# A change to a kernel

A Trainium2 kernel in Tile. Each change is traced through the code before it is run; then its result is given, and at the end why.

## The inputs

From the reference program:

~~~python
D_MODEL = 2048
BATCH = 1
SEQ = 256
DEPTH = 2
N_MIXERS = 4
EPS = 1e-6
CHUNK = 64
RET_HEADS = 8
RET_DK = D_MODEL // RET_HEADS
RET_DV = 2 * RET_DK
RET_IN = 2 * RET_HEADS * RET_DK + 2 * RET_HEADS * RET_DV
ROPE_BASE = 10000.0
CONV_WIDTH = 3
GLA_HEADS = 4
GLA_DK = D_MODEL // 2 // GLA_HEADS
GLA_DV = D_MODEL // GLA_HEADS
GLA_GATE_RANK = 16
GLA_GATE_TAU = 16.0
GLA_IN = 2 * GLA_HEADS * GLA_DK + 2 * GLA_HEADS * GLA_DV + GLA_GATE_RANK
POOL_WINDOWS = (2, 4, 8, 16)
POOL_GROUPS = len(POOL_WINDOWS)
POOL_GROUP = D_MODEL // POOL_GROUPS
D_FF = -(-8 * D_MODEL // (3 * 256)) * 256
N_RET = (DEPTH + 3) // N_MIXERS
N_CONV = (DEPTH + 2) // N_MIXERS
N_GLA = (DEPTH + 1) // N_MIXERS
N_POOL = DEPTH // N_MIXERS
kernel_name = "interleaved_hybrid_ret_conv_gla_pool_adaln"
_drawn_inputs = setup_inputs
def setup_inputs(seed: int = 0) -> dict:
    key = jax.random.key(seed)
    ks = jax.random.split(key, 20)
    D = D_MODEL
    return {
        "x": _normal(ks[0], (BATCH, SEQ, D), 1.0),
        "c": _normal(ks[1], (BATCH, D), 1.0),
        "positions": jnp.broadcast_to(jnp.arange(SEQ, dtype=jnp.int32), (BATCH, SEQ)),
        "w_mod": _normal(ks[2], (DEPTH, D, 6 * D), 0.5 * D ** -0.5),
        "b_mod": _normal(ks[3], (DEPTH, 6 * D), 0.02),
        "norm1_g": 1.0 + _normal(ks[4], (DEPTH, D), 0.02),
        "norm2_g": 1.0 + _normal(ks[5], (DEPTH, D), 0.02),
        "ret_w_in": _normal(ks[6], (N_RET, D, RET_IN), D ** -0.5),
        "ret_w_out": _normal(ks[7], (N_RET, RET_HEADS * RET_DV, D), (RET_HEADS * RET_DV) ** -0.5),
        "conv_w_in": _normal(ks[8], (N_CONV, D, 3 * D), D ** -0.5),
        "conv_w": _normal(ks[9], (N_CONV, CONV_WIDTH, D), CONV_WIDTH ** -0.5),
        "conv_w_out": _normal(ks[10], (N_CONV, D, D), D ** -0.5),
        "gla_w_in": _normal(ks[11], (N_GLA, D, GLA_IN), D ** -0.5),
        "gla_w_gate_up": _normal(ks[12], (N_GLA, GLA_GATE_RANK, GLA_HEADS * GLA_DK), GLA_GATE_RANK ** -0.5),
        "gla_b_gate": _normal(ks[13], (N_GLA, GLA_HEADS * GLA_DK), 0.02),
        "gla_w_out": _normal(ks[14], (N_GLA, GLA_HEADS * GLA_DV, D), (GLA_HEADS * GLA_DV) ** -0.5),
        "pool_w": _normal(ks[15], (N_POOL, POOL_GROUPS, POOL_GROUP, POOL_GROUP), POOL_GROUP ** -0.5),
        "pool_scale": 1.0 + _normal(ks[16], (N_POOL, D), 0.1),
        "ffn_w_in": _normal(ks[17], (DEPTH, D, 2 * D_FF), D ** -0.5),
        "ffn_w_out": _normal(ks[18], (DEPTH, D_FF, D), D_FF ** -0.5),
        "final_g": 1.0 + _normal(ks[19], (D,), 0.02),
    }
def setup_inputs(seed=0):
    import zlib
    import numpy as np
    out = dict(_drawn_inputs(seed))
    spreads = {}
    factors = {'norm1_g': 3.43, 'norm2_g': 6.381, 'final_g': 2.92}
    for name, (base, spread) in spreads.items():
        noise = np.random.default_rng([zlib.crc32(name.encode()), seed]).standard_normal(out[name].shape)
        drawn = base * np.exp(spread * noise) if base else spread * noise
        out[name] = __import__('jax').numpy.asarray(drawn.astype(out[name].dtype))
    for name, factor in factors.items():
        out[name] = (out[name] * factor).astype(out[name].dtype)
    return out
~~~

## The kernel

This version passes the check below. Parts that the changes do not touch are left out, as marked.

~~~python
import math
from contextlib import ExitStack
import numpy as np
import concourse.bass as bass
import concourse.tile as tile
from concourse import mybir
from concourse._compat import with_exitstack
F32 = mybir.dt.float32
F32R = mybir.dt.float32r
I32 = mybir.dt.int32
AF = mybir.ActivationFunctionType
ALU = mybir.AluOpType
PSUM = bass.MemoryType.PSUM
P = 128
D = 2048
S = 256
KT = D // P
DEPTH = 2
EPS = 1e-6
HEADS = 8
DK = 256
DV = 512
DFF = 5632
FT = DFF // P
CONV_W = 3
ROPE_BASE = 10000.0
CHUNK = 2048
HALF = 1024
SPANS = (((0, 1), (0, 2)), ((2, 3), (0, 6)), ((0, 1), (2, 10)), ((2, 3), (6, 12)), ((4,), (0, 16)))
HEAD_ORDER = (4, 0, 2, 1, 5, 3, 6, 7)
ROW_STEPS = (1.4, 2.0)
START_RAWS = 4
LEAD = 6
ROOTS_AT, SPREAD_AT = 1, 3
TAIL_ROWS = 6
IN_SEVEN, OUT_SEVEN, TURNS_AT, BESIDE_CB, BESIDE_SUMS = (3, 5), (2, 4, 6), 2, 40, 48
LAST_TILES = 20, 24
STORE_AT, LOAD_AT = 0, 2
LEAD_RET, LEAD_CONV, LEAD_FFN = 6, 4, 2
AHEAD = 2
MOD_LEAD = 64
MOST = 0.045
MOD_PRIO = -300
STEPS = (8, 8, 20)
RAW_BUFS = 3
PART_BUFS = 4
LEFT, ENDS, EARLIER = 8, 2, 120
Q0, K0, V0, G0 = 0, HEADS * DK, 2 * HEADS * DK, 2 * HEADS * DK + HEADS * DV
SH1, SC1, GT1, SH2, SC2, GT2 = range(6)
class Group:
    def __init__(self, cols, width=P, ks=range(KT)):
        self.items = [c if isinstance(c, tuple) else (c, width) for c in cols]
        self.cols, self.ks = [c for c, _ in self.items], list(ks)
        self.n = sum(w for _, w in self.items) // P
    def blocks(self):
        return [(k, c, w) for k in self.ks for c, w in self.items]
    def uses(self):
        return [(self, k, c, w) for k in self.ks for c, w in self.items]
def ret_in_groups():
    qkg, v = [], []
    for h in range(HEADS):
        q = [Q0 + h * DK + i * P for i in range(2)]
        k = [K0 + h * DK + i * P for i in range(2)]
        qkg.append([q, k, [(G0 + h * DV, DV)]])
        v.append(Group([V0 + h * DV], DV))
    done = [0] * HEADS
    spans = []
    for heads, (a, b) in SPANS:
        assert all(done[h] == a for h in heads)
        for h in heads:
            done[h] = b
        spans.append(Group([c for h in heads for part in qkg[h] for c in part], ks=range(a, b)))
    rest = [[Group(c, ks=range(done[h], KT)) for c in qkg[h]] for h in range(HEADS)]
    return spans, list(zip(rest, v))
def led(cols):
    return [Group(cols[:LEAD])] + [Group([c]) for c in cols[LEAD:]]
def out_groups(parts, tail, lead):
    cols = [c * P for c in range(KT)]
    out = []
    for ks in parts:
        led = cols[:lead]
        out.append([Group(led, ks=ks[:-tail])] + [Group([c], ks=ks[-tail:]) for c in led])
        out[-1] += [Group([c], ks=ks) for c in cols[lead:]]
    return out
def halves(rows):
    n = rows // P // 2
    return [range(n), range(n, 2 * n)]
def head_rows():
    n = DV // P
    ks = [n * h + i for h in HEAD_ORDER for i in range(n)]
    return [ks[: len(ks) // 2], ks[len(ks) // 2 :]]
def conv_in_groups():
    return led([part * D + j * P for j in range(KT) for part in range(3)])
def ffn_in_groups():
    n = FT // 2
    cols = [[part * DFF + j * P for j in range(s * n, (s + 1) * n) for part in range(2)] for s in range(2)]
    return [led(cols[0]), [Group([c]) for c in cols[1]]]
RET_SPANS, RET_HEADS = ret_in_groups()
FIRST_KS = SPANS[0][1][1]
RET_OUT = out_groups(head_rows(), DV // P, LEAD_RET)
CONV_IN = conv_in_groups()
CONV_OUT = out_groups([range(KT)], 1, LEAD_CONV)[0]
FFN_IN = ffn_in_groups()
FFN_OUT = out_groups(halves(DFF), 2, LEAD_FFN)
class Seven:
    n = 2 * DV // P
    def __init__(self, cols, ks):
        self.cols, self.ks = cols, list(ks)
    def blocks(self):
        (a, b), (i, j) = self.cols, self.ks
        return [(i, a, DV), (i, b, DV), (j, b, DV), (j, a, DV)]
    def uses(self):
        return [(self, None, n, DV) for n in ("B22", "B21", "T1", "T3", "B11", "T2", "T4")]
def in_pairs(cols, rows, sevens):
    return [Seven(cols, r) if i in sevens else Group(cols, DV, ks=r) for i, r in rows]
def last_in():
    n, rows = LAST_TILES[0], [(i, [2 * i, 2 * i + 1]) for i in range(KT // 2)]
    cols = [part * DFF + j * P for j in range(n - 4, n) for part in range(2)]
    firsts = [Group(cols[:LEAD])] + [Group([c]) for c in cols[LEAD:]]
    fours = [[*range(0, n - 4, 4)], [*range(n, FT, 4)]]
    return firsts, [[in_pairs([j * P, DFF + j * P], rows, IN_SEVEN) for j in js] for js in fours]
def last_out(part):
    first, n = part * LAST_TILES[0], LAST_TILES[part]
    order = list(range(n // 2))
    if not part:
        a, b = order[-2:]
        order = order[:5] + [a, order[6], b, order[5], order[7]]
    rows = [(i, [first + 2 * i, first + 2 * i + 1]) for i in order]
    out = []
    for c in range(0, D, 2 * DV):
        cols, rest = [c, c + DV], 0
        if part and c + 2 * DV == D:
            rest = TAIL_ROWS // 2
        out.append(in_pairs(cols, rows[: len(rows) - rest], OUT_SEVEN))
        if rest:
            out[-1] += [Group([col], DV, ks=[k for _, r in rows[-rest:] for k in r]) for col in cols]
    return out
LAST_FIRSTS, LAST_IN = last_in()
LAST_OUT = [last_out(part) for part in range(2)]
def in_use_order():
    for g in RET_SPANS:
        yield "ret_w_in", 0, g
    for n, h in enumerate(HEAD_ORDER):
# ... lines 144 to 149 left out
    for layer in range(DEPTH):
# ... lines 151 to 155 left out
        for part in range(2):
            ins, outs = FFN_IN[part], FFN_OUT[part]
            if layer == DEPTH - 1:
                ins, outs = sum(LAST_IN[part], [] if part else LAST_FIRSTS), sum(LAST_OUT[part], [])
            for g in ins:
                yield "ffn_w_in", layer, g
            for g in outs:
                yield "ffn_w_out", layer, g
def laid_out(arrays):
    total = sum(g.n * P * len(g.ks) for _, _, g in in_use_order())
    out = np.empty((total // CHUNK, P, CHUNK), np.float32)
    at = 0
    for key, i, g in in_use_order():
        assert not isinstance(g, Seven) or at % CHUNK == 0
        for k, c, w in g.blocks():
            o = at % CHUNK
            out[at // CHUNK, :, o : o + w] = arrays[key][i, k * P : (k + 1) * P, c : c + w]
            at += w
    assert at == total and total % CHUNK == 0
    return out
def columns(v):
    return np.ascontiguousarray(v.reshape(-1, P).T)
def table():
    inv = ROPE_BASE ** -np.linspace(0.0, 1.0, DK // 2)
    gamma = 1.0 - 2.0 ** (-5.0 - np.arange(HEADS))
    lag = np.arange(S)[None, :] - np.arange(P)[:, None]
    decay = np.where(lag >= 0, gamma[:, None, None] ** np.maximum(lag, 0), 0.0) * DK**-0.5
    parts = [inv[:, None], np.eye(P), decay.transpose(1, 0, 2).reshape(P, HEADS * S)]
    return np.ascontiguousarray(np.concatenate(parts, axis=1).astype(np.float32))
@with_exitstack
def trunk(ctx: ExitStack, tc: tile.TileContext, x_in, c_in, pos_in, w_mod, cols_in, gain_in, tab_in, w_all, out):
    nc = tc.nc
    const = ctx.enter_context(tc.tile_pool(name="const", bufs=1))
    work = ctx.enter_context(tc.tile_pool(name="work", bufs=2))
    wpool = ctx.enter_context(tc.tile_pool(name="wpool", bufs=PART_BUFS))
    ps = ctx.enter_context(tc.tile_pool(name="ps", bufs=8, space=PSUM))
    serial = [0]
    def name(s):
        serial[0] += 1
        return f"{s}_{serial[0]}"
    def tmp(tag, shape=(P, S), dtype=F32, pool=work, bufs=None):
        return pool.tile(list(shape), dtype, tag=tag, name=name(tag), bufs=bufs)
    ctx.enter_context(tc.manual_schedule(engines={mybir.EngineType.PE}))
    ones = const.tile([P, P], F32, tag="ones", name="ones")
    nc.vector.memset(ones, 1.0)
    cb = const.tile([P, D], F32, tag="cb", name="cb")
    const.tile([P, BESIDE_CB], F32, tag="beside_cb", name="beside_cb")
    x4 = [const.tile([P, 4, S], F32, tag=f"x{i}", name=f"x{i}") for i in range(0, KT, 4)]
    x = [t[:, j, :] for t in x4 for j in range(4)]
    n_cols = cols_in.shape[1]
    cols = const.tile([P, n_cols], F32, tag="cols", name="cols")
    at = [0]
    def taken(n):
        at[0] += n
        return cols[:, at[0] - n : at[0]]
# ... lines 211 to 214 left out
    tab = const.tile([P, 1 + P], F32, tag="tab", name="tab")
    inv_freq, ident = tab[:, 0:1], tab[:, 1 : 1 + P]
    half = const.tile([P, 2], F32, tag="half", name="half")
# ... lines 218 to 220 left out
    mod_a = [[const.tile([P, KT], F32, tag=f"a{l}{i}", name=f"a{l}{i}") for i in range(2)] for l in range(DEPTH)]
    mod_s = [[const.tile([P, KT], F32, tag=f"s{l}{i}", name=f"s{l}{i}") for i in range(2)] for l in range(DEPTH)]
    mod_g = [[const.tile([P, KT], F32, tag=f"g{l}{i}", name=f"g{l}{i}") for i in range(2)] for l in range(DEPTH)]
    def mod_raw(t, pool=wpool, bufs=RAW_BUFS):
        raw = pool.tile([P, CHUNK], F32, tag="raw", name=name("raw"), bufs=bufs)
        nc.sync.dma_start(raw, w_mod[t])
        return raw
    def modulation(layer, which, j):
        t = layer * 6 * KT + which * KT + j
        raw = mod_raw(t)
# ... lines 231 to 235 left out
        if which in (SC1, SC2):
            m = tmp("mcol", (P, 1), bufs=4)
            nc.gpsimd.tensor_scalar(m, total, b, 1.0, op0=ALU.add, op1=ALU.add)
            dst = mod_a[layer][norm][:, j : j + 1]
            nc.gpsimd.tensor_tensor(dst, m, gain[norm][layer][:, j : j + 1], op=ALU.mult)
        else:
            dst = (mod_s if which in (SH1, SH2) else mod_g)[layer][norm][:, j : j + 1]
            nc.gpsimd.tensor_tensor(dst, total, b, op=ALU.add)
    todo = []
    for layer in range(DEPTH):
        order = [GT1, SC2, SH2, GT2] if layer == 0 else [SC1, SH1, GT1, SC2, SH2, GT2]
        todo += [(layer, which, j) for which in order for j in range(KT)]
    n_mod = len(todo)
    todo.reverse()
    first = RET_SPANS[0].n * FIRST_KS
    early = sum(g.n * len(g.ks) for g in RET_SPANS)
    plan_mod = [(early, 0), (1024, 18), (1984, 49), (5184, n_mod)]
    units, allowed = [0], [0.0]
    def paced(n):
        units[0] += n
        due = 0
        for (a, i), (b, j) in zip(plan_mod, plan_mod[1:]):
            if units[0] >= a:
                due = min(j, i + (units[0] - a) * (j - i) // (b - a))
        allowed[0] = min(allowed[0] + n * MOST, 2.0) if n <= 64 else 0.0
        while todo and n_mod - len(todo) < due and allowed[0] >= 1.0:
            allowed[0] -= 1.0
            modulation(*todo.pop())
    def needed(layer, which, last=KT - 1):
        while any(m[:2] == (layer, which) and m[2] <= last for m in todo):
            modulation(*todo.pop())
    groups = [g for _, _, g in in_use_order()]
    order = [use for g in groups for use in g.uses()]
    order.reverse()
    ready, place, raws, fetched, n_fetched = [], [None], [], [], [0]
    in_seven, n = set(), 0
    for g in groups:
        if isinstance(g, Seven):
            in_seven.add(n // CHUNK)
        n += g.n * P * len(g.ks)
    pieces = [(i, p) for i in range(w_all.shape[0]) for p in ((2, 3, 4, 5) if i in in_seven else (0, 1))]
    def fetch():
        raw = wpool.tile([P, CHUNK], F32, tag="raw", name=name("raw"), bufs=RAW_BUFS)
        nc.sync.dma_start(raw, w_all[n_fetched[0]])
        n_fetched[0] += 1
        fetched.append(raw)
    def prepare(between=None):
        if prepared[0] == len(pieces):
            return
        block, piece = pieces[prepared[0]]
        prepared[0] += 1
        if piece in (0, 2):
            if not fetched:
                fetch()
            raws[:] = [fetched.pop(0)]
            while first <= units[0] < early and len(fetched) < RAW_BUFS - 1 and n_fetched[0] < w_all.shape[0]:
                fetch()
        whole = raws[0]
        b = [whole[:, i : i + DV] for i in range(0, CHUNK, DV)]
        raw = whole[:, :HALF] if piece in (0, 4) else whole[:, HALF:]
        if piece == 2:
            nc.vector.tensor_tensor(differences, whole[:, DV : 3 * DV], whole[:, : 2 * DV], op=ALU.subtract)
        elif piece == 3:
            raw = differences
        elif piece == 4:
            nc.vector.tensor_tensor(b[1], b[2], differences[:, :DV], op=ALU.subtract)
        elif piece == 5:
            nc.vector.tensor_tensor(b[3], b[3], b[1], op=ALU.subtract)
            raw = b[3]
        width = raw.shape[1]
        hi = wpool.tile([P, HALF], F32R, tag="hi", name=name("hi"))[:, :width]
        lo = wpool.tile([P, HALF], F32R, tag="lo", name=name("lo"))[:, :width]
        nc.scalar.copy(hi, raw)
        if between:
            between()
        if piece == 1 and ahead_now[0] > AHEAD:
            nc.scalar.mul(lo, hi.bitcast(F32), -1.0)
            nc.gpsimd.dma_start(lo, w_all[block, :, HALF:], accum_op=ALU.add)
        else:
            nc.vector.tensor_tensor(lo, raw, hi.bitcast(F32), op=ALU.subtract)
        ready.append((hi, lo, width))
    prepared, ahead_now = [0], [AHEAD]
    def take(group, k, col, width=P):
        assert order.pop() == (group, k, col, width)
        i = place[0] or 0
        if i == 0:
            if place[0] == 0:
                ready.pop(0)
            while len(ready) < 1 + ahead_now[0] * (units[0] >= first):
                n = len(ready)
                prepare()
                if len(ready) == n:
                    break
        place[0] = (i + width) % ready[0][2]
        return [t[:, i : i + width] for t in ready[0][:2]]
    def bank():
        return ps.tile([P, 2, S], F32, tag="bank", name=name("bank"))
    asides, since = [], [0]
    def ticked(n):
        since[0] += n
        if asides and since[0] >= asides[0][0]:
            asides.pop(0)[1]()
            since[0] = 0
    def product(g, act, base=0, before=None, banks=None, last=True):
        fresh = not banks
        banks = banks or [bank() for _ in g.cols]
        for k in g.ks:
            if before:
                before(k)
            h = act[k - base]
            for c, pt in zip(g.cols, banks):
                hi, lo = take(g, k, c)
                nc.tensor.matmul(
                    pt, hi, h, start=fresh and k == g.ks[0], stop=False, skip_group_check=True
                )
                nc.tensor.matmul(
                    pt[:, 1, :], lo, h[:, 0, :], start=False, stop=last and k == g.ks[-1], skip_group_check=True
                )
            ticked(len(g.cols))
        paced(len(g.cols) * len(g.ks))
        return banks
    def thrice(o, x, w, first, last):
        (hi, lo), (w_hi, w_lo) = x, w
        nc.tensor.matmul(o, hi, w_hi, start=first, stop=False)
        nc.tensor.matmul(o, hi, w_lo, start=False, stop=False)
        nc.tensor.matmul(o, lo, w_hi, start=False, stop=last)
    def half_of(h, t):
        return [h[:, i, t * P : (t + 1) * P] for i in range(2)]
    def by_token(banks, hi, lo, h, first, last, halves=range(2)):
        for t in halves:
            thrice(banks[t], half_of(h, t), (hi, lo), first, last)
# ... lines 367 to 391 left out
    def summed(pt, dst=None, at=slice(0, S)):
        low = tmp("low", bufs=3)
        nc.scalar.copy(low[:, at], pt[:, 1, at])
        dst = tmp("sum", bufs=4) if dst is None else dst
        nc.vector.tensor_tensor(dst, pt[:, 0, at], low[:, at], op=ALU.add)
        return dst
    def split(dst, src, at=slice(None)):
        nc.scalar.copy(dst[:, 0, at], src)
        nc.vector.tensor_tensor(dst[:, 1, at], src, dst[:, 0, at].bitcast(F32), op=ALU.subtract)
    def squares(acc, t, tag="acc"):
        if acc is None:
            acc = tmp(tag, bufs=1)
            nc.scalar.activation(acc, t, AF.Square)
        else:
            sq = tmp("sq", bufs=2)
            nc.scalar.activation(sq, t, AF.Square)
            nc.vector.tensor_tensor(acc, acc, sq, op=ALU.add)
        return acc
    def norm_sums(accs, between=None):
        pt = bank()
        for i, acc in enumerate(accs):
            if i and between:
                between()
            for t in range(2):
                nc.tensor.matmul(
                    pt[:, 0, t : t + 1], acc[:, t * P : (t + 1) * P], ones[:, 0:1],
                    start=i == 0 and t == 0, stop=i == len(accs) - 1, skip_group_check=True,
                )
        return pt
    def norm_roots(pt, n):
        return roots_of(pt[:, 0, 0:2], n)
    def roots_of(total, n):
        r = tmp("rs", (P, 2), bufs=4)
        nc.vector.tensor_scalar(r, total, 1.0 / n, EPS, op0=ALU.mult, op1=ALU.add)
        r2 = tmp("rs", (P, 2), bufs=4)
        nc.gpsimd.tensor_tensor(r2, r, half, op=ALU.pow)
        return r2
    def norm_spread(r):
        pb = bank()
        for t in range(2):
            nc.tensor.matmul(
                pb[:, 0, t * P : (t + 1) * P], r[:, t : t + 1].to_broadcast([P, P]), ident, start=True, stop=True
            )
        return pb[:, 0, :]
    def rstd(accs, n):
        return norm_spread(norm_roots(norm_sums(accs), n))
    def scaled(j, rb, layer, norm):
        u = tmp("u", bufs=3)
        nc.vector.scalar_tensor_tensor(
            u, x[j], mod_a[layer][norm][:, j : j + 1], rb, op0=ALU.mult, op1=ALU.mult
        )
        return u
    def shifted(h, u, j, layer, norm):
        shift = mod_s[layer][norm][:, j : j + 1]
        nc.scalar.activation(h[:, 0, :], u, AF.Identity, bias=shift)
        nc.vector.scalar_tensor_tensor(
            h[:, 1, :], u, shift, h[:, 0, :].bitcast(F32), op0=ALU.add, op1=ALU.subtract
        )
    def modulated(h, j, rb, layer, norm):
        shifted(h, scaled(j, rb, layer, norm), j, layer, norm)
    hpool = ctx.enter_context(tc.tile_pool(name="hpool", bufs=1))
    hpool.tile([P, LEFT], F32, tag="aside", name="aside")
    h_all = hpool.tile([P, (KT + 1) * (ENDS + 2 * S)], F32R, tag="h", name="h")
    hpool.tile([P, 88], F32, tag="beside", name="beside")
    def rows_at(o):
        return [
            h_all[:, o + 2 * S * j : o + 2 * S * (j + 1)].rearrange("p (a b) -> p a b", a=2) for j in range(KT)
        ]
    h = rows_at(EARLIER)
    raw_all = h_all.rearrange("p (k n) -> p k n", k=KT + 1)[:, :KT, :]
    def scaled_only(layer, norm, j):
        needed(layer, SC2 if norm else SC1, j)
        a = mod_a[layer][norm][:, j : j + 1]
        high, low = raw_all[:, j, ENDS : ENDS + S], raw_all[:, j, ENDS + S :]
        nc.scalar.activation(high, x[j], AF.Identity, scale=a)
        nc.vector.scalar_tensor_tensor(low, x[j], a, high.bitcast(F32), op0=ALU.mult, op1=ALU.subtract)
# ... lines 468 to 475 left out
        def more(n):
            while made[0] < n:
                modulated(h[made[0]], made[0], root, layer, norm)
                made[0] += 1
# ... lines 480 to 495 left out
        def total(pt, dst=None):
            low_end = tmp("end", (P, 1), bufs=4)
            nc.scalar.copy(low_end, pt[:, 1:2])
            end = tmp("end", (P, 1), bufs=4)
            nc.scalar.activation(end, pt[:, 0:1], AF.Identity, bias=low_end)
            t = tmp("low", bufs=3)
            nc.vector.tensor_tensor(t, pt[:, 2:], root, op=ALU.mult)
            dst = tmp("sum", bufs=4) if dst is None else dst
            nc.scalar.activation(dst, t, AF.Identity, bias=end)
            return dst
        return [lambda dst=None, pt=pt: total(pt, dst) for pt in banks]
    def output(groups, act, which, last, after=None, base=None):
# ... lines 508 to 529 left out
    with ExitStack() as inner:
        rm = inner.enter_context(tc.tile_pool(name="rmid", bufs=1))
        def angles():
            both = rm.tile([P, 2, S], I32, tag="mid17", name=name("angles"))
# ... lines 534 to 546 left out
            def angle():
                nc.vector.tensor_copy(ang, pos)
                nc.vector.tensor_scalar(ang, ang, inv_freq, None, op0=ALU.mult)
            def turns(turn):
                nc.vector.tensor_scalar(k, ang, 1.0 / two_pi, turn, op0=ALU.mult, op1=ALU.add)
                nc.vector.tensor_scalar(k, k, magic, None, op0=ALU.add)
                nc.vector.tensor_scalar(k, k, -magic, None, op0=ALU.add)
            def rest_of(dst, shift):
                r = ang
                for part in parts:
                    nc.vector.scalar_tensor_tensor(dst, k, -part, r, op0=ALU.mult, op1=ALU.add)
                    r = dst
                if shift:
                    nc.vector.tensor_scalar(r, r, shift, None, op0=ALU.add)
                nc.vector.tensor_scalar(r, r, 3.1415925, -3.1415925, op0=ALU.min, op1=ALU.max)
            def functions():
                for dst in (sin, cos):
                    nc.scalar.activation(dst, dst, AF.Sin)
# ... lines 565 to 568 left out
        sin = rm.tile([P, S], F32, tag="sin", name="sin")
        cos = rm.tile([P, S], F32, tag="cos", name="cos")
        ahead = {}
        free, tag_of = [f"mid{n}" for n in range(20)], {}
        def rm_tile(key, dtype=F32):
            tag_of[key] = free.pop(0)
            return rm.tile([P, 2, S], dtype, tag=tag_of[key], name=name("rm"))
        def held(key, pt):
            if key in ahead:
                nc.vector.tensor_tensor(ahead[key], ahead[key], pt, op=ALU.add)
            else:
                ahead[key] = rm_tile(key)
                nc.scalar.copy(ahead[key], pt)
        with tc.tile_pool(name="start", bufs=1) as sp:
            raws_of, totals = {}, {}
            def loaded(which, k):
                if k < KT:
                    raws_of[which, k] = mod_raw(which * KT + k, sp, START_RAWS)
            def reduced(which, k):
                if k < KT:
                    raw = raws_of.pop((which, k))
                    total = totals[which, k] = tmp("msum", (P, 1), bufs=4)
                    nc.vector.scalar_tensor_tensor(raw, raw, 1.0, cb, op0=ALU.mult, op1=ALU.mult, accum_out=total)
            def column(which, k):
                dst = (mod_a if which == SC1 else mod_s)[0][0][:, k : k + 1]
                if which == SC1:
                    scale, bias = gain[0][0][:, k : k + 1], gain_1[:, k : k + 1]
                else:
                    scale, bias = 1.0, b_mod[:, which * KT + k : which * KT + k + 1]
                nc.scalar.activation(dst, totals.pop((which, k)), AF.Identity, bias=bias, scale=scale)
                return dst
            normed_x = {}
            def norm_two(i):
                t = normed_x[i] = rm.tile([P, 2, S], F32, tag=f"mid{18 + i % 2}", name=name("two"))
                both = x4[i // 2][:, 2 * (i % 2) : 2 * (i % 2) + 2, :]
                nc.vector.tensor_tensor(t, both, rb.unsqueeze(1).to_broadcast([P, 2, S]), op=ALU.mult)
            def row(k):
                a, b = (column(SC1, k), column(SH1, k)) if k else first_cols
                t = normed_x[k // 2][:, k % 2, :]
                full = tmp("u", bufs=3)
                if k:
                    nc.scalar.activation(full, t, AF.Identity, bias=b, scale=a)
                else:
                    nc.vector.tensor_scalar(full, t, a, b, op0=ALU.mult, op1=ALU.add)
                nc.scalar.activation(h[k][:, 0, :], t, AF.Identity, bias=b, scale=a)
                return lambda: nc.vector.tensor_tensor(
                    h[k][:, 1, :], full, h[k][:, 0, :].bitcast(F32), op=ALU.subtract
                )
            def both_reduced(k):
                reduced(SC1, k + 1)
                after_scale(k)
                ahead_of(k + 2)
            def after_scale(k):
                reduced(SH1, k + 1)
                if k % 2 == 0 and k + 2 < KT:
                    norm_two(k // 2 + 1)
            def ahead_of(k):
                loaded(SC1, k)
                loaded(SH1, k)
                if k < FIRST_KS + 2:
                    fetch()
            with tc.manual_schedule(engines={mybir.EngineType.DVE, mybir.EngineType.Activation}):
                c_row = sp.tile([1, D], F32, tag="raw", name=name("raw"), bufs=START_RAWS)
# ... lines 632 to 641 left out
                eps = const.tile([P, 1], F32, tag="eps", name="eps")
# ... lines 643 to 649 left out
                def silu(i):
                    nc.scalar.activation(cb[:, 2 * S * i : 2 * S * i + 2 * S], spread_c[i], AF.Silu)
                def square(i):
                    sq = [rm.tile([P, 2, S], F32, tag=f"mid{2 * i + n}", name=name("sq")) for n in range(2)]
                    for n in range(2):
                        nc.scalar.activation(sq[n], x4[i][:, 2 * n : 2 * n + 2, :], AF.Square)
                    return sq
                def added(a, b):
                    for n in range(2):
                        nc.vector.tensor_tensor(a[n], a[n], b[n], op=ALU.add)
# ... lines 660 to 668 left out
                gain_1 = const.tile([P, KT], F32, tag="gain1", name="gain1")
# ... lines 670 to 683 left out
                def before(k):
                    low = []
                    prepare(lambda: low.append(row(k)))
                    low[0]()
# ... lines 688 to 702 left out
            def more(n):
                while due and step[0] >= due[0][0]:
                    due.pop(0)[1]()
                step[0] += n / (2.0 * HEADS)
            def span(g):
                n = g.n // 2
                return packed(
                    g, h, before=lambda k: more(n), between=lambda k: more(n), banks=[bank() for _ in range(n)]
                )
# ... lines 712 to 725 left out
        rp = inner.enter_context(tc.tile_pool(name="rpool", bufs=1))
        def rope(s, tag, ours):
            a = tmp("qa", (P, 2, S), pool=rp, bufs=1)
            nc.vector.tensor_tensor(a, s, cos.unsqueeze(1).to_broadcast([P, 2, S]), op=ALU.mult)
            b = s if ours else tmp("qs", (P, 2, S), pool=rp, bufs=1)
            nc.vector.tensor_tensor(b, s, sin.unsqueeze(1).to_broadcast([P, 2, S]), op=ALU.mult)
            nc.vector.tensor_tensor(a[:, 0, :], a[:, 0, :], b[:, 1, :], op=ALU.subtract)
            nc.vector.tensor_tensor(a[:, 1, :], a[:, 1, :], b[:, 0, :], op=ALU.add)
            dst = rp.tile([P, 2, 2, S], F32R, tag=tag, name=name(tag))
            nc.scalar.copy(dst[:, 0, :, :], a)
            nc.vector.tensor_tensor(dst[:, 1, :, :], a, dst[:, 0, :, :].bitcast(F32), op=ALU.subtract)
            return dst
        def gate(s):
            g = rp.tile([P, 2, S], F32, tag="sg", name=name("sg"), bufs=2)
            nc.scalar.activation(g, s, AF.Silu)
            return g.rearrange("p a b -> p (a b)")
        def values(head, g):
            pts = packed(g, h)
            v = rp.tile([P, 2, 2, DV], F32R, tag="v", name=name("v"))
            for t, pt in enumerate(pts):
                o = pt.rearrange("p a b -> p (a b)")
                nc.scalar.copy(v[:, t, 0, :], o)
                nc.vector.tensor_tensor(v[:, t, 1, :], o, v[:, t, 0, :].bitcast(F32), op=ALU.subtract)
            return v
        def scores(head, q, k):
            decay = rp.tile([P, S], F32, tag="decay", name=name("decay"), bufs=1)
            nc.sync.dma_start(decay, tab_in[:, 1 + P + head * S : 1 + P + (head + 1) * S])
            both = []
            for jt in range(2):
# ... lines 755 to 768 left out
                sp = rp.tile([P, 2, n], F32R, tag=f"sp{jt}", name=name("sp"))
# ... lines 770 to 772 left out
        def mixed(head, both, v, sg):
            total = tmp("osum", (P, 2), bufs=2)
            pts, os = [], []
            def outputs(t):
                pt = bank().rearrange("p a b -> p (a b)")
                pts.append(pt)
                n = 0
                for jt in range(t + 1):
                    sp = both[jt][:, :, (t - jt) * P : (t - jt + 1) * P]
                    for i, j in ((0, 0), (0, 1), (1, 0)):
                        nc.tensor.matmul(pt, sp[:, i, :], v[:, jt, j, :], start=n == 0, stop=n == 3 * t + 2)
                        n += 1
                sq = rp.tile([P, DV], F32, tag="o", name=name("sq"), bufs=2)
                nc.scalar.activation(sq, pt, AF.Square, accum_out=total[:, t : t + 1])
            def normed_outputs():
                r = roots_of(total, DV)
                for t, pt in enumerate(pts):
                    o = rp.tile([P, DV], F32, tag="o", name=name("o"), bufs=2)
                    nc.vector.scalar_tensor_tensor(o, pt, r[:, t : t + 1], sg[t], op0=ALU.mult, op1=ALU.mult)
                    os.append(o)
            def last_outputs():
                outputs(1)
                normed_outputs()
            def ends():
                turned = [bank() for _ in range(2)]
                for t, o in enumerate(os):
                    for i in range(4):
                        nc.tensor.transpose(
                            turned[i // 2][:, i % 2, t * P : (t + 1) * P], o[:, i * P : (i + 1) * P], ident
                        )
                for i in range(4):
                    n = 4 * head + i
                    mid[n] = rm_tile(("mid", n), F32R)
                    split(mid[n], turned[i // 2][:, i % 2, :])
            return list(zip(STEPS, [lambda: outputs(0), last_outputs, ends]))
# ... lines 808 to 821 left out
        def projections(head):
            q = rope(*pair(head, 0), "q", (head, 0) in ahead)
            k = rope(*pair(head, 1), "k", (head, 1) in ahead)
            v = values(head, RET_HEADS[head][1])
            sp = scores(head, q, k)
            sg = [gate(s) for s in pair(head, 2)]
            asides.extend(mixed(head, sp, v, sg))
            since[0] = 0
        def ret_out(part, last):
            after = (lambda j: scaled_only(0, 1, j)) if last else None
            acc = output(RET_OUT[part], mid, (0, GT1), last, after, base=0)
            assert not asides
            for n in range(len(mid)):
                if ("mid", n) in tag_of:
                    free.append(tag_of.pop(("mid", n)))
            return acc
# ... lines 838 to 844 left out
    mpool = mixing.enter_context(tc.tile_pool(name="mpool", bufs=1))
    def sums(g):
        (pt,) = product(g, h)
        return lambda dst=None: summed(pt, dst)
    def silu_times(a, b, g1, m):
        s = a()
        nc.scalar.activation(g1, s, AF.Silu)
        s = b()
        nc.vector.tensor_tensor(m, s, g1, op=ALU.mult)
    for part, groups in enumerate(FFN_IN):
        mid = [mpool.tile([P, 2, S], F32R, tag=f"mid{i}", name=name("mid")) for i in range(FT // 2)]
# ... lines 856 to 865 left out
    mid = [mpool.tile([P, 2, S], F32R, tag=f"mid{i}", name=name("mid")) for i in range(KT)]
    pending, done = [], 0
    for i, g in enumerate(CONV_IN):
        pending += [sums(g)] if i else normed(acc, 1, 0, g)
        while len(pending) >= 3:
            pb, pc, pu = pending[:3]
            pending = pending[3:]
            j = done
            b, c, u = pb(tmp("bsum", pool=mpool, bufs=2)), pc(), pu()
            cu = tmp("cu", (P, CONV_W - 1 + S), pool=mpool, bufs=2)
            nc.vector.memset(cu[:, : CONV_W - 1], 0.0)
            nc.vector.tensor_tensor(cu[:, CONV_W - 1 :], c, u, op=ALU.mult)
            y = tmp("y", pool=mpool, bufs=2)
            nc.vector.tensor_scalar(y, cu[:, 0:S], conv_w[0][:, j : j + 1], None, op0=ALU.mult)
            for i in range(1, CONV_W):
# ... lines 881 to 888 left out
    mpool = ctx.enter_context(tc.tile_pool(name="last", bufs=1))
    dram = ctx.enter_context(tc.tile_pool(name="dram", bufs=1, space=bass.MemoryType.DRAM))
    mpool.tile([P, 120], F32, tag="apart", name="apart")
    h = rows_at(EARLIER)
    def mids(n):
        return [mpool.tile([P, 2, 2, S], F32R, tag=f"mid{i}", name=name("mid")) for i in range(n // 2)]
    first_mid = mids(max(LAST_TILES))[: LAST_TILES[0] // 2]
    xt = [mpool.tile([P, D], F32, tag=f"xt{t}", name=f"xt{t}") for t in range(2)]
    def at(v, c):
        return v[:, c * DV : (c + 1) * DV]
    def turn(t, c):
        pt = bank().rearrange("p a b -> p (a b)")
        for j in range(4):
            nc.tensor.transpose(pt[:, j * P : (j + 1) * P], x[4 * c + j][:, t * P : (t + 1) * P], ident)
        nc.scalar.copy(at(xt[t], c), pt)
    needed(1, GT2)
    in_cb = const.tile([P, D], F32R, tag="cb", name="in_cb")
    tokens_sums = [
        v.rearrange("p (i n) -> p i n", i=2) for v in (in_cb[:, : 6 * P], in_cb[:, 6 * P : 12 * P])
    ] + [mpool.tile([P, 2, 3 * P], F32R, tag="sums_of_tokens", name="sums_of_tokens")]
    def tokens_sums_of(a11, a21, a12, a22, third, others):
        u = tmp("u512", (P, DV), pool=mpool, bufs=3)
        s1, s2, s4, s3 = [u[:, n * P : (n + 1) * P] for n in range(4)]
        nc.vector.tensor_tensor(s3, a11, a21, op=ALU.subtract)
        nc.vector.tensor_tensor(s1, a21, a22, op=ALU.add)
        nc.vector.tensor_tensor(s2, s1, a11, op=ALU.subtract)
        nc.vector.tensor_tensor(s4, a12, s2, op=ALU.subtract)
        split(third, s3)
        n = 3 * P // len(others)
        for i, dst in enumerate(others):
            split(dst, u[:, i * n : (i + 1) * n])
    def parts(both):
        return [both[:, i, t * P : (t + 1) * P] for i in range(2) for t in range(2)]
    in_sums = {}
    def made_in_sums():
        tmp("beside_sums", (P, BESIDE_SUMS), bufs=1)
        for i in IN_SEVEN:
            both = tmp("u512", (P, 2, S), pool=mpool, bufs=3)
            for n in range(2):
                k = 2 * i + n
                high, low = [h[k].bitcast(F32)[:, v, :] for v in range(2)]
                nc.vector.tensor_tensor(both[:, n, :], high, low, op=ALU.add)
            tag = "low" if in_sums else "u"
            in_sums[i] = [tmp(tag, (P, 2, P), F32R, bufs=3) for _ in range(3)]
            tokens_sums_of(*parts(both), h[2 * i][:, :, P:], in_sums[i])
    def three(v):
        return [v[:, :, n * P : (n + 1) * P] for n in range(3)]
    turns = [lambda t=t, c=c: turn(t, c) for c in range(4) for t in range(2)]
    gate_of = [at(flat[c // 2], c % 2) for c in range(4)]
    gain_of = []
    gate_row = dram.tile([KT, P], F32, tag="gate_row", name="gate_row")
    def gate_stored():
        needed(1, GT2)
        pt = bank()
        nc.tensor.transpose(pt[:KT, 0, :P], mod_g[1][1], ident)
        row = tmp("row", (KT, P), pool=mpool, bufs=1)
        nc.scalar.copy(row, pt[:KT, 0, :P])
        nc.sync.dma_start(gate_row, row)
    def spread():
        whole = gate_row.rearrange("a b -> (a b)").unsqueeze(0)
        for i in range(2):
            o = slice(i * D // 2, (i + 1) * D // 2)
            nc.sync.dma_start(flat[i], whole[:, o].broadcast_to([P, D // 2]))
    total = mpool.tile([P, 2, 4], F32, tag="total", name="total")
    sums_of = mpool.tile([P, 2], F32, tag="sums", name="sums")
    def flat_bank():
        return bank().rearrange("p a b -> p (a b)")
    def gated(t, c, v, priority):
        xs = at(xt[t], c)
        with tc.high_priority(offset=priority):
            nc.vector.tensor_tensor(v, v, gate_of[c], op=ALU.mult)
            nc.vector.tensor_tensor(xs, xs, v, op=ALU.add)
    def added(t, c, pt, last):
        u, xs = tmp("u512", (P, DV), pool=mpool, bufs=3), at(xt[t], c)
        nc.vector.tensor_tensor(u, pt, gate_of[c], op=ALU.mult)
        nc.vector.tensor_tensor(xs, xs, u, op=ALU.add)
# ... lines 965 to 969 left out
        if c == 2:
            some = sums_of[:, t : t + 1]
            nc.gpsimd.tensor_tensor(some, total[:, t, 0:1], total[:, t, 1:2], op=ALU.add)
            nc.gpsimd.tensor_tensor(some, some, total[:, t, 2:3], op=ALU.add)
            nc.gpsimd.tensor_scalar(some, some, 1.0 / D, EPS, op0=ALU.mult, op1=ALU.add)
    def sevens(g, act, base, sums, ours, banks, first, last):
        s1, s2, s4 = [[v[:, n, :] for n in range(2)] for v in sums]
        (a11, s3), (a12, a22) = [[half_of(act[k - base], t) for t in range(2)] for k in g.ks]
        p1, p5, p6, p7 = [(b, first, last) for b in banks]
        for use, x, (o, a, z) in zip(g.uses(), (s4, a12, s1, s3, a11, s2, a22), (
            (ours[0, 1], False, False), (ours[0, 0], False, False), p5, p7, p1, p6, (ours[1, 0], False, False)
        )):
            thrice(o, x, take(*use), a, z)
            if use[2] in ("B21", "T3", "T2"):
                paced(4)
        paced(4)
    def mixed_sums(banks):
        p1, p5, p6, p7 = banks
        u1, u3 = at(flat[3], 0), at(flat[3], 1)
        u2, u4 = [tmp("u512", (P, DV), pool=mpool, bufs=3) for _ in range(2)]
        nc.scalar.copy(u1, p1)
        nc.vector.tensor_tensor(u2, p6, u1, op=ALU.add)
        nc.vector.tensor_tensor(u3, p7, u2, op=ALU.add)
        nc.vector.tensor_tensor(u4, p5, u3, op=ALU.add)
        nc.vector.tensor_tensor(u2, p5, u2, op=ALU.add)
        return {(0, 0): u1, (1, 0): u3, (1, 1): u4, (0, 1): u2}
# ... lines 996 to 1011 left out
    waiting = []
    def gathered(groups, act, base, sums, beside=None, mixed=None):
        ours = {(t, j): flat_bank() for t in range(2) for j in range(2)}
        banks, n = [], len(sums)
        for i, g in enumerate(groups):
            if beside:
                beside(i)
            if i == TURNS_AT and waiting:
                waiting.pop(0)()
            if isinstance(g, Seven):
                n -= 1
                banks = banks or [flat_bank() for _ in range(4)]
                of = sums[(g.ks[0] - base) // 2]
                sevens(g, act, base, of, ours, banks, n == len(sums) - 1, n == 0)
                if not n:
                    extra = mixed_sums(banks)
                    if mixed:
                        mixed(extra)
                continue
            if len(g.cols) == 1:
                tail = TAIL_ROWS if g is groups[-1] else 0
                late, j = [], g.cols[0] // DV % 2
                for k in g.ks:
                    weights = take(g, k, *g.items[0])
                    rows = (act[k - base], False, k == g.ks[-1])
                    if tail:
                        late.append((*weights, *rows))
                    else:
                        by_token([ours[t, j] for t in range(2)], *weights, *rows)
                    paced(g.n)
                for t in range(2):
                    for args in late:
                        by_token([ours[t, j] for t in range(2)], *args, halves=[t])
                    added(t, g.cols[0] // DV, ours[t, j], True)
                    if tail:
                        stored(t)
                continue
            for k in g.ks:
                for j, item in enumerate(g.items):
                    ends = i == 0 and k == g.ks[0], g is groups[-1] and k == g.ks[-1]
                    by_token([ours[t, j] for t in range(2)], *take(g, k, *item), act[k - base], *ends)
                paced(g.n)
        return ours, extra
    def last_input(groups, pairs, seven):
        ours, extra = gathered(groups, h, 0, in_sums)
        for (t, j), pt in ours.items():
            nc.vector.tensor_tensor(extra[t, j], pt, extra[t, j], op=ALU.add)
        ms = []
        for t in range(2):
            m = extra[t, 0]
            nc.scalar.activation(m, m, AF.Silu)
            nc.vector.tensor_tensor(m, m, extra[t, 1], op=ALU.mult)
            ms.append(m)
        def turned():
            for n, (dst, of) in enumerate(zip(pairs, seven)):
                pt = bank()
                for i in range(2):
                    for t, m in enumerate(ms):
                        c = slice((2 * n + i) * P, (2 * n + i + 1) * P)
                        nc.tensor.transpose(pt[:, i, t * P : (t + 1) * P], m[:, c], ident)
                if of is not None:
                    both = tmp("u512", (P, 2, S), pool=mpool, bufs=3)
                    nc.scalar.copy(both, pt)
                nc.scalar.copy(dst[:, :, 0, :], pt)
                nc.vector.tensor_tensor(dst[:, :, 1, :], pt, dst[:, :, 0, :].bitcast(F32), op=ALU.subtract)
                if of is not None:
                    tokens_sums_of(*parts(both), dst[:, 0, :, P:], [of])
        waiting.append(turned)
    def last_output(part, c, groups, act, base):
        final = part and c
        def beside(i):
            if not part and not c and i == STORE_AT:
                gate_stored()
            if not part and not c and i == LOAD_AT:
                spread()
            if part and not c and i == LOAD_AT:
                last_gain = hpool.tile([P, D], F32, tag="h", name="last_gain")
                nc.sync.dma_start(last_gain, gain_in.broadcast_to([P, D]))
                gain_of.extend(at(last_gain, v) for v in range(4))
        def mixed(extra):
            for (t, j), v in extra.items():
                gated(t, c + j, v, 0)
        sums = {i: three(v) for i, v in zip(OUT_SEVEN, tokens_sums)}
        ours, extra = gathered(groups, act, base, sums, beside, mixed if final else None)
        if final:
            return
        for (t, j), pt in ours.items():
            nc.vector.tensor_tensor(extra[t, j], pt, extra[t, j], op=ALU.add)
        for (t, j), v in extra.items():
            gated(t, c + j, v, MOD_PRIO)
            if part:
                xs, n = at(xt[t], c + j), c + j
                nc.scalar.activation(v, xs, AF.Square, accum_out=total[:, t, n : n + 1])
                nc.vector.tensor_tensor(xs, xs, gain_of[n], op=ALU.mult)
    def first_rows(pairs):
        pending, done = [], 0
        for i, g in enumerate(LAST_FIRSTS):
            pending += [sums(g)] if i else normed(acc, 1, 1, g)
            while len(pending) >= 2:
                both = tmp("u512", (P, 2, S), pool=mpool, bufs=3)
                g1, m = both[:, 0, :], both[:, 1, :]
                silu_times(*pending[:2], g1, m)
                pending = pending[2:]
# ... lines 1115 to 1117 left out
                turn_of()
    for part in range(2):
        n = LAST_TILES[part] // 2
        mid = mids(LAST_TILES[part]) if part else first_mid
        if not part:
            first_rows(mid[-2:])
            made_in_sums()
            ahead_now[0] = AHEAD + 1
        for i, groups in enumerate(LAST_IN[part]):
            seven = [tokens_sums[OUT_SEVEN.index(q)] if q in OUT_SEVEN else None for q in (2 * i, 2 * i + 1)]
            last_input(groups, mid[2 * i : 2 * i + 2], seven)
        act = [mid[k // 2][:, k % 2] for k in range(2 * n)]
        for c, groups in enumerate(LAST_OUT[part]):
            last_output(part, 2 * c, groups, act, part * LAST_TILES[0])
    assert not todo
def kernel(**inputs):
    import concourse.bacc as bacc
    from concourse.bass_utils import run_bass_kernel_spmd
    a = {k: np.asarray(v) for k, v in inputs.items()}
# ... lines 1137 to 1148 left out
    }
    arrays["w_all"] = laid_out(a)
    nc = bacc.Bacc("TRN2", target_bir_lowering=False, num_devices=1)
    aps = {
        k: nc.dram_tensor(k, v.shape, mybir.dt.from_np(v.dtype), kind="ExternalInput").ap() for k, v in arrays.items()
    }
    out = nc.dram_tensor("out", (2, P, D), F32, kind="ExternalOutput").ap()
    with tile.TileContext(nc) as tc:
        trunk(
            tc,
            *[aps[k] for k in ("x_in", "c_in", "pos_in", "w_mod", "cols_in", "gain_in", "tab_in", "w_all")],
            out,
        )
# ... lines 1162 to 1165 left out
~~~

## The check

Each version is built for the chip and then run in the instruction-level simulator with its race detector on. The run must end, and the outputs must be finite and agree with the reference within bounds. A version can fail by a data race, a semaphore race, a deadlock, NaN or inf, wrong values, a read of memory that it has not written, or a refusal by the build. The simulator fills memory that was never written with NaN and refuses most reads of bytes that still belong to an earlier tile. Tile gives a tile its slot at its first write; tiles of one tag take their slots in the order in which the code first writes them, while other ready work may be reordered; a deadlock over slots is found when the kernel is built. The race detector takes semaphore waits and drains, with what follows from them, as order. Queue order serves between TensorE's matmuls and transposes, except in the row-tile case below; on another engine it does not order a compute instruction's write after an earlier compute instruction's read, whatever the distance. It also counts as data races, when nothing orders them, two engines on one PSUM bank and 32-partition quadrant, reads included; two matmuls from different row tiles of one tiling mode into one bank and quadrant; and two Pool instructions in which different Q7 cores both read or both write the same 16 partitions, the cores being counted from each operand's start partition. A wait on an engine's compute instruction covers its earlier compute instructions. Most reads of SBUF or PSUM bytes last written under another tensor's name are refused, padding included.

## Change 1, to the kernel above

~~~diff
--- before.py
+++ after.py
@@ -33,7 +33,7 @@
 LEAD = 6
 ROOTS_AT, SPREAD_AT = 1, 3
 TAIL_ROWS = 6
-IN_SEVEN, OUT_SEVEN, TURNS_AT, BESIDE_CB, BESIDE_SUMS = (3, 5), (2, 4, 6), 2, 40, 48
+IN_SEVEN, OUT_SEVEN, TURNS_AT, BESIDE_CB, BESIDE_SUMS = (3, 4, 6), ((1, 3, 4, 6), (1, 3, 5, 7)), 2, 40, 48
 LAST_TILES = 20, 24
 STORE_AT, LOAD_AT = 0, 2
 LEAD_RET, LEAD_CONV, LEAD_FFN = 6, 4, 2
@@ -131,7 +131,7 @@
         cols, rest = [c, c + DV], 0
         if part and c + 2 * DV == D:
             rest = TAIL_ROWS // 2
-        out.append(in_pairs(cols, rows[: len(rows) - rest], OUT_SEVEN))
+        out.append(in_pairs(cols, rows[: len(rows) - rest], OUT_SEVEN[part]))
         if rest:
             out[-1] += [Group([col], DV, ks=[k for _, r in rows[-rest:] for k in r]) for col in cols]
     return out
@@ -273,7 +273,10 @@
         if isinstance(g, Seven):
             in_seven.add(n // CHUNK)
         n += g.n * P * len(g.ks)
+    last_block = min(in_seven) - IN_SEVEN[0]
     pieces = [(i, p) for i in range(w_all.shape[0]) for p in ((2, 3, 4, 5) if i in in_seven else (0, 1))]
+    def low_by_dma(block, piece):
+        return piece == 1 and block >= last_block
     def fetch():
         raw = wpool.tile([P, CHUNK], F32, tag="raw", name=name("raw"), bufs=RAW_BUFS)
         nc.sync.dma_start(raw, w_all[n_fetched[0]])
@@ -308,9 +311,9 @@
         nc.scalar.copy(hi, raw)
         if between:
             between()
-        if piece == 1 and ahead_now[0] > AHEAD:
+        if low_by_dma(block, piece):
             nc.scalar.mul(lo, hi.bitcast(F32), -1.0)
-            nc.gpsimd.dma_start(lo, w_all[block, :, HALF:], accum_op=ALU.add)
+            nc.gpsimd.dma_start(lo, w_all[block, :, piece * HALF : (piece + 1) * HALF], accum_op=ALU.add)
         else:
             nc.vector.tensor_tensor(lo, raw, hi.bitcast(F32), op=ALU.subtract)
         ready.append((hi, lo, width))
@@ -904,8 +907,9 @@
     needed(1, GT2)
     in_cb = const.tile([P, D], F32R, tag="cb", name="in_cb")
     tokens_sums = [
-        v.rearrange("p (i n) -> p i n", i=2) for v in (in_cb[:, : 6 * P], in_cb[:, 6 * P : 12 * P])
-    ] + [mpool.tile([P, 2, 3 * P], F32R, tag="sums_of_tokens", name="sums_of_tokens")]
+        [v.rearrange("p (i n) -> p i n", i=2)] for v in (in_cb[:, : 6 * P], in_cb[:, 6 * P : 12 * P])
+    ] + [[mpool.tile([P, 2, 3 * P], F32R, tag="sums_of_tokens", name="sums_of_tokens")]]
+    single_sums = [in_cb[:, n * P : (n + 2) * P].rearrange("p (i n) -> p i n", i=2) for n in (12, 14)]
     def tokens_sums_of(a11, a21, a12, a22, third, others):
         u = tmp("u512", (P, DV), pool=mpool, bufs=3)
         s1, s2, s4, s3 = [u[:, n * P : (n + 1) * P] for n in range(4)]
@@ -922,17 +926,20 @@
     in_sums = {}
     def made_in_sums():
         tmp("beside_sums", (P, BESIDE_SUMS), bufs=1)
+        for tag, n in (("u", 3), ("low", 3), ("sum", 4)):
+            single_sums.extend(tmp(tag, (P, 2, P), F32R, bufs=n) for _ in range(n))
         for i in IN_SEVEN:
             both = tmp("u512", (P, 2, S), pool=mpool, bufs=3)
             for n in range(2):
                 k = 2 * i + n
                 high, low = [h[k].bitcast(F32)[:, v, :] for v in range(2)]
                 nc.vector.tensor_tensor(both[:, n, :], high, low, op=ALU.add)
-            tag = "low" if in_sums else "u"
-            in_sums[i] = [tmp(tag, (P, 2, P), F32R, bufs=3) for _ in range(3)]
+            in_sums[i] = [single_sums.pop() for _ in range(3)]
             tokens_sums_of(*parts(both), h[2 * i][:, :, P:], in_sums[i])
+        if single_sums[2:]:
+            tokens_sums.append([single_sums.pop() for _ in range(3)])
     def three(v):
-        return [v[:, :, n * P : (n + 1) * P] for n in range(3)]
+        return [v[0][:, :, n * P : (n + 1) * P] for n in range(3)] if len(v) == 1 else v
     turns = [lambda t=t, c=c: turn(t, c) for c in range(4) for t in range(2)]
     gate_of = [at(flat[c // 2], c % 2) for c in range(4)]
     gain_of = []
@@ -1075,7 +1082,7 @@
                 nc.scalar.copy(dst[:, :, 0, :], pt)
                 nc.vector.tensor_tensor(dst[:, :, 1, :], pt, dst[:, :, 0, :].bitcast(F32), op=ALU.subtract)
                 if of is not None:
-                    tokens_sums_of(*parts(both), dst[:, 0, :, P:], [of])
+                    tokens_sums_of(*parts(both), dst[:, 0, :, P:], of)
         waiting.append(turned)
     def last_output(part, c, groups, act, base):
         final = part and c
@@ -1091,7 +1098,7 @@
         def mixed(extra):
             for (t, j), v in extra.items():
                 gated(t, c + j, v, 0)
-        sums = {i: three(v) for i, v in zip(OUT_SEVEN, tokens_sums)}
+        sums = {i: three(v) for i, v in zip(OUT_SEVEN[part], tokens_sums)}
         ours, extra = gathered(groups, act, base, sums, beside, mixed if final else None)
         if final:
             return
@@ -1124,7 +1131,8 @@
             made_in_sums()
             ahead_now[0] = AHEAD + 1
         for i, groups in enumerate(LAST_IN[part]):
-            seven = [tokens_sums[OUT_SEVEN.index(q)] if q in OUT_SEVEN else None for q in (2 * i, 2 * i + 1)]
+            due = OUT_SEVEN[part]
+            seven = [tokens_sums[due.index(q)] if q in due else None for q in (2 * i, 2 * i + 1)]
             last_input(groups, mid[2 * i : 2 * i + 2], seven)
         act = [mid[k // 2][:, k % 2] for k in range(2 * n)]
         for c, groups in enumerate(LAST_OUT[part]):
~~~

### Trace

1. Hunks in diff order.
 - Constants: `IN_SEVEN` (3, 5) → (3, 4, 6). `OUT_SEVEN` (2, 4, 6) → one tuple per part, (1, 3, 4, 6) and (1, 3, 5, 7).
 - `last_out`: `in_pairs` gets `OUT_SEVEN[part]`, which alters the layout of `w_all`.
 - `last_block` and `low_by_dma` are new and choose which pieces take the accumulating DMA.
 - `prepare`: the condition on `ahead_now[0]` becomes `low_by_dma(block, piece)`; the source slice is written with `piece`.
 - `tokens_sums` entries become lists; `single_sums` takes columns 12P to 16P of `in_cb`.
 - `made_in_sums`: ten tiles of tags "u", "low" and "sum" join `single_sums`; the in-sums and a fourth token-sum entry are popped from it.
 - `three`, `turned`, `last_output` and the `seven` line follow the list form and the per-part tuple.

2. Layout. Does `assert not isinstance(g, Seven) or at % CHUNK == 0` still hold? A pair `Group` has 2 rows of 2 × 512 columns, 2048 in all; a `Seven` has four blocks of 512, also 2048. Both are one CHUNK, so swapping kinds moves no later offset. It holds.

3. Which pieces use the DMA? The first Seven of the first `LAST_IN[0]` group is row pair 3, after three one-block groups, so `last_block = min(in_seven) - 3` is the first block of that group. For piece 1, `piece * HALF : (piece + 1) * HALF` is 1024:2048, equal to the old `HALF:`. The change of condition lets piece 1 of that first block go by DMA while `first_rows` is finishing. `lo` is written by `nc.scalar.mul` and then accumulated from gpsimd, the only issuer of accumulating DMAs by the Trainium skill's DMA page. The tile dependency orders the two. This closes.

4. `single_sums`. Start: two views of `in_cb`, of 256 columns each (12P:14P and 14P:16P, ending at 2048 = D). Then 3 "u", 3 "low", 4 "sum": 12 entries.
 - Pair 3 pops sum3, sum2, sum1.
 - Pair 4 pops sum0, low2, low1.
 - Pair 6 pops low0, u2, u1.
 - Left: two views and u0. `single_sums[2:]` is non-empty, so the fourth entry is [u0, view 14, view 12].
 `tokens_sums` has 4 entries, matching the 4 in each `OUT_SEVEN[part]`. Each [P, 2, P] F32R tile is 1024 bytes a partition, as a [P, S] F32 tile of those tags is, so nothing grows.

5. Are the sums read under the right indices? With three destinations `n = 3 * P // len(others)` is P, and columns 0, P, 2P of `u` are s1, s2, s4, the order that `sevens` unpacks. With one destination n is 3P and `three` cuts it in the same order. `sums[(g.ks[0] - base) // 2]` gives 3, 4, 6 for the inputs; in part 1, ks 22 with base 20 gives 1. Each lookup hits. Each token sum is written by `turned` for its own q before the Seven of that q is met in code order.

6. PSUM banks. `ps` has `bufs=8` and `bank()` has one tag, so eight slots. In `gathered`, four `ours` tiles get slots at their first writes, and `banks = banks or [flat_bank() for _ in range(4)]` adds four at the first Seven. That is all eight. Where does `waiting.pop(0)()` fall relative to that?
 - `last_input`: Groups at i = 0, 1, 2, first Seven at i = 3. `turned` runs at i == TURNS_AT = 2, with four `ours` live plus its own two banks: six. The four banks come at i = 3, after `turned`'s banks can be freed by its copies. This is safe.
 - Old `last_output`: first Seven at position 2, but the pop precedes the `isinstance` test within that trip. Also safe.
 - New `last_output`, part 0, c = 0: `order` is [0, 1, 2, 3, 4, 8, 6, 9, 5, 7], and pair 1 is a Seven, at i = 1.

7. Is `waiting` non-empty on that call? `LAST_IN[0]` has four entries (`range(0, 16, 4)`). The first `last_input` appends one closure; each later one pops the previous and appends its own. After the fourth, one is left, for mid[6] and mid[7]. It is popped in `LAST_OUT[0][0]` at i = 2.

8. The trips of that call by hand.
 - i = 0: `gate_stored()` takes one bank, which its copy into `row` frees. Then `by_token` for both columns first-writes ours[0,0], ours[1,0], ours[0,1], ours[1,1]: four slots.
 - i = 1: `sevens` for pair 1 writes p5, p7, p1, p6, each through `thrice`: four more, eight slots held.
 - i = 2: `turned` does `pt = bank()` and then `nc.tensor.transpose(pt[:, i, t * P : (t + 1) * P], m[:, c], ident)`. This is the first write of a ninth tile while eight are live.

9. Can any of the eight be released before that transpose? The `ours` tiles are written by every later group and read only after `gathered` returns, in `nc.vector.tensor_tensor(extra[t, j], pt, extra[t, j], op=ALU.add)`. The p tiles are read by `mixed_sums`, called only when `n` reaches 0, after the Seven of pair 6 at i = 6. TensorE is under `tc.manual_schedule(engines={mybir.EngineType.PE})`, entered on `ctx` for the whole of `trunk`, so the transposes come before the matmuls of i = 2 to 9. The transpose waits for a slot whose release waits for matmuls behind it on the same engine.

10. Would another order break the cycle? Pair 6 needs `act[12]` and `act[13]`, halves of mid[6], which `turned` itself writes by `nc.scalar.copy(dst[:, :, 0, :], pt)` and the subtraction. Pair 7 at the end needs mid[7]. So the last accesses of both sets of four depend on the waiting transposes by data. No ordering frees a bank, and the wait is circular whatever the scheduler does.

11. Remaining places. Part 1 has the same shape: pair 1 is a Seven at i = 1, and a closure from the sixth `last_input` waits until i = 2. `in_cb` columns 12P to 16P are written by `split` into the fourth entry before their first read. The left-out lines of `added` and `stored` might use the tag "sum"; they are not guessed at and come later in the program.

12. Weighing. The layout, the DMA choice, the sum tiles and the indices close. Moving the first output Seven to position 1, ahead of TURNS_AT = 2, demands a ninth bank with eight pinned, certain on every schedule. A deadlock over slots is found at build time, before any value is computed. The forecast is a deadlock found by the build.

Verdict before the run: it deadlocks (chance of passing: 3 in 100).

### Result

The version deadlocked.

~~~text
DeadlockException: Deadlock detected!
Tile last_gain_23198 (needed by I-23199, InstDMACopy from kernel.py::1096) is waiting for a slot of tag 'h' of pool 'hpool' (bufs=1); all of that tag's slots are held by h_97.
Tile bank_3751_20285 (needed by I-20286, InstMatmult from kernel.py::1078) is waiting for a slot of tag 'bank' of pool 'ps' (bufs=8); all of that tag's slots are held by bank_3727_20193, bank_3728_20194, bank_3729_20195, bank_3730_20196, bank_3737_20235, bank_3738_20236, bank_3739_20237, bank_3740_20238.
Tile hi_3757_20331 (needed by I-20333, InstTensorCopy from kernel.py::311) is waiting for a slot of tag 'hi' of pool 'wpool' (bufs=4); all of that tag's slots are held by hi_3744_20252, hi_3746_20262, hi_3749_20276, hi_3755_20314.
Tile raw_3775_20423 (needed by I-20424, InstDMACopy from kernel.py::282) is waiting for a slot of tag 'raw' of pool 'wpool' (bufs=3); all of that tag's slots are held by raw_3748_20273, raw_3761_20358, raw_3770_20400.
If the tiles on a line above must be live at the same time, raise bufs= for their tag or give some of them another tag.
  line 1164, in kernel: with tile.TileContext(nc) as tc:
~~~

## Trying a fix

Steps 8 and 9 hold: bank_3751, the transpose at line 1078, lacks a slot; bank_3727 to 3730 are the four `ours`, bank_3737 to 3740 the four p banks. `turned` must run before the first Seven, at index 1 in both parts, so `TURNS_AT` becomes 1.

~~~diff
--- before.py
+++ after.py
@@ -34,5 +34,5 @@
 ROOTS_AT, SPREAD_AT = 1, 3
 TAIL_ROWS = 6
-IN_SEVEN, OUT_SEVEN, TURNS_AT, BESIDE_CB, BESIDE_SUMS = (3, 4, 6), ((1, 3, 4, 6), (1, 3, 5, 7)), 2, 40, 48
+IN_SEVEN, OUT_SEVEN, TURNS_AT, BESIDE_CB, BESIDE_SUMS = (3, 4, 6), ((1, 3, 4, 6), (1, 3, 5, 7)), 1, 40, 48
 LAST_TILES = 20, 24
 STORE_AT, LOAD_AT = 0, 2
~~~

At index 1 the pop precedes `sevens`, so four `ours` and two transpose banks make six; copies free the two before the p banks need slots. The closure's inputs are complete when the preceding `last_input` returns, and every `mid` is still written before its pair. A hidden fault may remain: the "sum" tiles now stay live, and the left-out lines of `stored` could want that tag. More Seven products also change rounding. Both seem less likely than a pass. Chance of passing: 77 in 100.

The patched version passed the check.

The pass confirms that six banks suffice before the first Seven and that no second fault stops the check; the patched version was not run on a chip. The patch cures the fault and keeps the whole change. It gives up one group of matmuls between each closure's making and its transposes, in `last_input` as well. The one constant also mends part 1, which no run tested alone.

## Why change 1 failed

The deciding rule is Tile's slot rule: a ninth tile of a tag with `bufs=8` waits for a release, and here every release depends on work behind the waiting transpose. The count of eight comes from the code. The kernel before the change was protected by its first output Seven, pair 2, sitting at i = 2: the pop precedes the `isinstance` test within that trip, so the two transpose banks came first.

On a chip. The build stops while the instructions are being ordered, so no program exists and nothing reaches a chip.

The trace in hindsight. The forecast was right, by the true cause. Step 8 decided it, with steps 9 and 10 closing the cycle. Step 9 is loose in one phrase: the `ours` tiles are "written by every later group". A Seven writes ours[0, 1], ours[0, 0] and ours[1, 0], leaving ours[1, 1] to the pair groups; the last group, pair 7, is one, so the finding stands. Step 11 named the same shape in part 1, which the failing build did not show by itself; there the last Seven, pair 7, reads mid[7], which an earlier closure writes, so the Sevens do not need the waiting closure's `mid`, but PE order would still pin the four p tiles. The pass of the patched version shows that the checker accepts the accumulating DMA and `single_sums`, which steps 3 and 4 closed. Step 11 left the lines of `added` and `stored` open without guessing, and they brought no fault.

To carry over. When a change moves the first Seven of an output group, compare its position with `TURNS_AT` and count the live "bank" tiles at the deferred transposes: eight pinned plus one is a cycle if the holders need the transposes' result, or if their release waits for matmuls queued behind the transposes.
